# A change to a kernel

A Trainium2 kernel in raw Bass. Each change is traced through the code before it is run; then its result is given, and at the end why.

## The inputs

From the reference program:

~~~python
D_MODEL = 1024
BATCH = 1
SEQ = 512
DEPTH = 2
N_MEM = 256
NORM_EPS = 1e-6
ROPE_THETA = 500000.0
HEAD_DIM = 64
ROT_DIM = HEAD_DIM // 4
BLOCK = 128
LRU_WIDTH = D_MODEL
LRU_HEADS = 4
LRU_HEAD_DIM = LRU_WIDTH // LRU_HEADS
CONV_WIDTH = 4
LRU_C = 8.0
B_HEADS = 8
B_WIDTH = B_HEADS * HEAD_DIM
DILATED_PATTERN = ((128, 1), (512, 4), (2048, 16))
C_HEADS = 16
C_KV_HEADS = 2
C_WINDOW = 128
C_Q_WIDTH = C_HEADS * HEAD_DIM
C_KV_WIDTH = C_KV_HEADS * HEAD_DIM
C_QKV = C_Q_WIDTH + 2 * C_KV_WIDTH
XA_HEADS = 4
XA_HEAD_DIM = 128
XA_WIDTH = XA_HEADS * XA_HEAD_DIM
D_FF = -(-8 * D_MODEL // (3 * 256)) * 256
AB_IN = 2 * LRU_WIDTH + 3 * B_WIDTH
AB_SPLITS = (LRU_WIDTH, 2 * LRU_WIDTH, 2 * LRU_WIDTH + B_WIDTH, 2 * LRU_WIDTH + 2 * B_WIDTH)
AB_OUT = LRU_WIDTH + B_WIDTH
N_EVEN = (DEPTH + 1) // 2
N_ODD = DEPTH // 2
NEG = -1e30
kernel_name = "hybrid_rglru_dilated_swa_sink_block"
~~~

The reference program's inputs, by name, type and shape:

~~~text
x: float32 [1, 512, 1024]
mem: float32 [1, 256, 1024]
mix_norm: float32 [2, 1024]
ab_w_in: float32 [1, 1024, 3584]
lru_conv_w: float32 [1, 4, 1024]
lru_conv_b: float32 [1, 1024]
lru_wa: float32 [1, 4, 256, 256]
lru_ba: float32 [1, 4, 256]
lru_wx: float32 [1, 4, 256, 256]
lru_bx: float32 [1, 4, 256]
lru_lambda: float32 [1, 1024]
ab_w_out: float32 [1, 1536, 1024]
c_w_qkv: float32 [1, 1024, 1280]
c_b_qkv: float32 [1, 1280]
c_sinks: float32 [1, 16]
c_w_out: float32 [1, 1024, 1024]
c_b_out: float32 [1, 1024]
xa_norm: float32 [2, 1024]
xa_mem_norm: float32 [2, 1024]
xa_wq: float32 [2, 1024, 512]
xa_wkv: float32 [2, 1024, 1024]
xa_wo: float32 [2, 512, 1024]
ffn_norm: float32 [2, 1024]
ffn_w_gate_up: float32 [2, 1024, 5632]
ffn_w_down: float32 [2, 2816, 1024]
final_norm: float32 [1024]
~~~

## The kernel

This version passes the check below. Parts that the changes do not touch are left out, as marked.

~~~python
import concourse.bass as bass
from concourse import mybir
from contextlib import ExitStack
F32 = mybir.dt.float32
F32R = mybir.dt.float32r
ALU = mybir.AluOpType
ACT = mybir.ActivationFunctionType
AX = mybir.AxisListType
P = 128
T = 512
D = 1024
DB = D // P
# ... lines 13 to 18 left out
HD = 64
# ... lines 20 to 29 left out
QUADS = (CHUNK[0] - 2 * PLAIN, CHUNK[1])
PAIRS0 = {(0, 0): PLAIN, (0, 1): CHUNK[0] // 2, (1, 0): 11 + PLAIN, (1, 1): 11 + CHUNK[0] // 2}
QUAD0 = {(0, 0): 0, (0, 1): QUADS[0], (1, 0): sum(QUADS), (1, 1): sum(QUADS) + QUADS[0]}
QHALF = T // 2
Z_SLOT = {1: 0, 2: 2, 3: 7, 4: 3, 5: 4, 6: 5, 7: 6}
# ... lines 35 to 39 left out
for _l in (0, 1):
    if _l:
        STAGES += [("qkv_q0", 1, 4), ("qkv_kv", 1, 2), ("window", 2, 4), ("out1", 2, 4)]
    STAGES += [(f"xq{_l}", 1, 4), (f"xattn{_l}", 2, 2), (f"xo{_l}", 2, 2),
               (f"up{_l}0", PLAIN, 4), (f"quads{_l}0", QUADS[0], 0), (f"down{_l}0", 2, CHUNK[0] // 2),
# ... lines 45 to 65 left out
ROT = HD // 4
# ... lines 67 to 86 left out
def counts(lead, window, last=None):
    table, value = {}, 0
    for l in (0, 1):
        for c in (0, 1):
            order = [(0, i) for i in lead]
            for n in range(QUADS[c]):
                in_order = last if last and n + 1 == QUADS[c] else window
                order += [(n + later, i) for later, i in in_order if n + later < QUADS[c] and (n + later, i) not in order]
            for n, i in order:
                value += 1
                table[QUAD0[l, c] + n, i] = value
    return table
DONE = counts((1,), ((0, 5), (0, 2), (0, 6), (0, 3), (0, 7), (1, 1), (0, 4)), ((0, 5), (0, 6), (0, 2), (0, 7), (0, 3), (0, 4)))
# ... lines 100 to 106 stand in the diff
                t_width=MB * BANK, values=[(j, BANK * j, 0, T, j == 0) for j in range(MB)], width=TB * M)
def window_plan():
    chunks = ((0, 1), (2, 3))
    first = [max(i - 1, 0) for i in range(TB)]
# ... lines 111 to 121 left out
def trunk(nc, x, mem, w_in, w_gates, w_out0, w_qkv, w_out1, xa_wq, xa_wkv, xa_wo, w_gate_up, w_down,
          vectors, gains, mask0, mask1, rope_cos, rope_sin, identity, out):
    ctx = ExitStack()
    with ctx:
        base = 16512
        top = [base]
        def at(name, shape, dt, offset):
            return nc.alloc_sbuf_tensor_at(name, shape, dt, offset=offset)
        def zone(nbytes):
            top[0] += nbytes
# ... lines 132 to 142 stand in the diff
        z_lo = at("z_lo", [P, DB, T], F32R, z_zl)
        raw = at("raw", [P, SLOTS, 2, 512], F32, z_raw)
        w_hi = at("w_hi", [P, SLOTS, 2, 512], F32R, z_wh)
        w_lo = at("w_lo", [P, SLOTS, 2, 512], F32R, z_raw)
# ... lines 147 to 154 left out
        ff_g = at("ff_g", [P, 2, T], F32, z_y)
        ff_u = at("ff_u", [P, 2, T], F32, z_y + 4096)
# ... lines 157 to 159 left out
        mem_x0 = at("mem_x0", [P, DB, M], F32, z_v)
        mem_sq = at("mem_sq", [P, DB, M], F32, z_y + 8192)
        q0 = at("q0", [P, 4, T], F32, z_q)
        qx_hi, qx_lo = at("qx_hi", [P, 4, T], F32R, z_v), at("qx_lo", [P, 4, T], F32R, z_q)
        mk_hi, mk_lo = at("mk_hi", [P, XH, M], F32R, z_k), at("mk_lo", [P, XH, M], F32R, z_mk)
        mv_hi, mv_lo = at("mv_hi", [P, MB, 512], F32R, z_k + 4096), at("mv_lo", [P, MB, 512], F32R, z_mv)
        xpad = [at(f"xpad{i}", [P, T + CONV], F32, z_k + 2080 * i) for i in range(2)]
        k0 = at("k0", [P, 4, T], F32, z_k)
        k1 = at("k1", [P, 2, T], F32, z_k)
        m1 = at("m1", [P, 2 * TB * P], F32, z_k + 4096)
# ... lines 170 to 172 left out
        v0 = at("v0", [P, TB, 512], F32, z_v)
        k1_in = at("k1_in", [P, T], F32, z_v)
        v1_t = at("v1_t", [P, T], F32, z_v + 2048)
        v1 = at("v1", [P, TB, P], F32, z_v + 4096)
        mk = at("mk", [P, XH, M], F32, z_mk)
        mv = at("mv", [P, MB, 512], F32, z_mv)
        gate_i = at("gate_i", [P, 2, T], F32, z_mk)
        lru_d = at("lru_d", [P, 4, T], F32, z_mk)
        y_in = at("y_in", [P, 2, T], F32, z_mv)
        zf_hi, zf_lo = f_hi[:, 4:12, :], f_lo[:, 4:12, :]
        zq = at("zq", [P, 8, 4, QHALF], F32, z_zh)
        zq_lo = at("zq_lo", [P, 8, 4, QHALF], F32R, z_zh)
        zq_hi = at("zq_hi", [P, 7, 4, QHALF], F32R, z_q)
        quad_raw = at("quad_raw", [P, SLOTS, 4, 2 * P], F32, z_raw)
        quad_raw_lo = at("quad_raw_lo", [P, SLOTS, 4, 2 * P], F32R, z_raw)
        quad_hi = at("quad_hi", [P, 8, 4, P], F32R, z_wh)
# ... lines 189 to 194 stand in the diff
        sq = at("sq", [P, 2, T], F32, z_const)
        acc = at("acc", [P, T], F32, z_const + 4096)
        rstd = at("rstd", [P, T], F32, z_const + 6144)
# ... lines 198 to 206 left out
        cos_t = at("cos_t", [P, T], F32, z_small + 544)
# ... lines 208 to 213 left out
        assert z_small + 6240 <= nc.sbuf_usable_end, (z_small + 6240, nc.sbuf_usable_end)
        ps = ctx.enter_context(nc.psum_tensor("ps", [P, 8, BANK], F32))
        flat = ps[:, :, :].rearrange("p b n -> p (b n)")
        def bank(group, m):
            return (group % 2) * 4 + m
        def quad_block(q, i, j, lo=False):
            return (quad_raw_lo if lo else quad_raw)[:, 2 * (q % 2) + i - 1, :, P * (j - 1):P * j]
# ... lines 221 to 226 left out
        def kind_lo(q, i):
            if i in (1, 2):
                return quad_block(q, i, 1, True)
            if i == 3:
                return quad_block(q, 2, 2, True)
# ... lines 232 to 241 stand in the diff
            return [(l, c) for l in (0, 1) for c in (0, 1)]
        AFTER_RUN = {UNIT0[f"down{l}{c}"] + j: (QUAD0[l, c] + QUADS[c], j) for l, c in runs() for j in range(SLOTS)}
        def last_unit_done(eng, l, c):
# ... lines 245 to 253 left out
        def sem(name):
            return ctx.enter_context(nc.semaphore(name))
# ... lines 256 to 269 left out
        s_free = [sem("s_banks_free0"), sem("s_banks_free1")]
# ... lines 271 to 273 left out
        s_ff_prod, s_ff_hi, s_ff_lo = sem("s_ff_prod"), sem("s_ff_hi"), sem("s_ff_lo")
        s_zs = sem("s_z_scaled")
        s_zqh, s_zql = sem("s_quad_z_hi"), sem("s_quad_z_lo")
# ... lines 277 to 282 stand in the diff
        s_acc = sem("s_acc")
        s_ach, s_acl = sem("s_acc_hi"), sem("s_acc_lo")
        s_zh = sem("s_z_hi")
# ... lines 286 to 316 left out
        for name in ("xattn0", "xattn1"):
# ... lines 318 to 320 left out
            a["prob"] = [at(f"prob_{name}{i}", [P, a["width"]], F32, z_zh + 4 * a["width"] * i) for i in range(3)]
            z_turned = z_zh + 12 * a["width"]
# ... lines 323 to 325 left out
            assert z_turned + 16 * a["t_width"] <= z_raw
# ... lines 327 to 333 left out
        mx["prob"] = [at(f"prob_mixer{n}", [P, mx["width"]], F32, o)
                      for n, o in enumerate(early + early[:2] + [z_zh + 4 * wide, z_zh + 5 * wide])]
# ... lines 336 to 380 left out
        def free_needed(group):
            return 4 * (group // 2)
        block = ctx.enter_context(nc.Block())
        @block.sync
        def _(sp):
# ... lines 386 to 389 left out
            def unit(u, parts):
                u_static = seen[0]
                seen[0] += 1
                if u_static in AFTER_RUN:
                    quads, j = AFTER_RUN[u_static]
                    sp.wait_ge(s_p, DONE[quads - 2 + j // 2, 3])
                elif u_static >= SLOTS:
                    sp.wait_ge(s_used, u - SLOTS + 2)
                for lo, hi, src in parts:
                    sp.dma_start(raw[:, u_static % SLOTS, :, lo:hi], src).then_inc(s_raw[u_static % SLOTS], 32 // len(parts))
# ... lines 400 to 415 left out
            def ff(l, c):
# ... lines 417 to 425 left out
                for n in range(QUADS[c]):
                    q = QUAD0[l, c] + n
                    col = f0 + 256 * (n // 2 + (0 if c else PLAIN)) + D_FF * (n % 2)
                    for half in range(2):
# ... lines 430 to 432 left out
                        elif half == 0:
                            sp.wait_ge(s_p, DONE[q - 2, 1])
                            sp.wait_ge(s_v, SUMMED[q - 2, 3])
                        else:
                            sp.wait_ge(s_p, DONE[q - 2, 3])
# ... lines 438 to 460 left out
            sp.dma_start(cos_t[:], rope_cos).then_inc(s_rope, 16)
# ... lines 462 to 524 left out
        def _(pool):
# ... lines 526 to 550 left out
            def high_part(u, slot, u_static=None):
                if u_static in AFTER_RUN:
                    quads, j = AFTER_RUN[u_static]
                    pool.wait_ge(s_p, DONE[quads - 1, (5, 2, 3, 4)[j]])
# ... lines 555 to 568 left out
            for side in range(2):
                c = slice(256 * side, 256 * side + 256)
                pool.wait_ge(s_raw_first[side], 16)
# ... lines 572 to 621 left out
        def _(pe):
# ... lines 623 to 629 left out
            def group(g_static, g, u0_static, u0, units, rhs, done, n=T, before=None, hook=None, first=0, last=None,
                      attention_told=False, only=False, hook_at=None, hooks={}):
                for j in range(first, units if last is None else last):
# ... lines 633 to 635 left out
                    if j == 0:
                        if g_static >= 2:
                            pe.wait_ge(s_free[g_static % 2], 4 * (g_static // 2) + (g - g_static) * 2)
                    pe.wait_ge(s_lo, u0 + j + 1)
                    half = (u0_static + j) % SLOTS
                    for x_, (m, kk) in enumerate(order):
# ... lines 642 to 648 left out
                        hi, lo = rhs(k)
# ... lines 650 to 681 left out
            def stage(name, units, rhs, done, ready=None, norm=None, first=0):
                g0, u0, ng = GROUP0[name], UNIT0[name], GROUPS[name]
# ... lines 684 to 696 left out
                rest, at_g, at_u = ng - 1, g0 + 1, u0 + units
# ... lines 698 to 710 left out
            def ahead(name, units, rhs, done, ready, told=True):
                g0, u0 = GROUP0[name], UNIT0[name]
                return lambda j: group(g0, g0, u0, u0, units, rhs, done, before=ready, first=j, last=j + 1,
                                       attention_told=told)
            def norm_sum(norm, g):
# ... lines 716 to 719 left out
                pe.wait_ge(s_free[g % 2], free_needed(g))
# ... lines 721 to 738 left out
            def memory_sum(norm, g):
                pe.wait_ge(s_ms, 5)
                pe.wait_ge(s_free[g % 2], free_needed(g))
# ... lines 742 to 746 left out
            def z(k):
                return z_hi[:, k, :], z_lo[:, k, :]
            def f(k):
# ... lines 750 to 760 stand in the diff
                    pe.matmul(o, whi, zh, start=start and k == 0, stop=False, skip_group_check=True)
                    pe.matmul(o, whi, zl, start=False, stop=False, skip_group_check=True)
                    ins = pe.matmul(o, wlo, zh, start=False, stop=k == 3, skip_group_check=True)
                ins.then_inc(s_p, 1)
            def quads(l, c):
                g0, n_quads = GROUP0[f"quads{l}{c}"], QUADS[c]
                def first_product(n):
                    pe.wait_ge(s_free[(g0 + n) % 2], free_needed(g0 + n))
                    quad_product(l, QUAD0[l, c] + n, 1, home(g0, n, 1), True)
                first_product(0)
# ... lines 771 to 780 stand in the diff
                        pe.wait_ge(s_cp, COPIED[q, "u2"])
                        quad_product(l, q, 7, a, False)
# ... lines 783 to 795 stand in the diff
                g = GROUP0[a["name"]]
                pe.wait_ge(s_free[g % 2], free_needed(g))
                def scores(n):
# ... lines 799 to 839 left out
                pe.wait_ge(s_free[(g + 1) % 2], free_needed(g + 1))
# ... lines 841 to 903 left out
            def values_by_token():
                g, u0 = GROUP0["in_v"], UNIT0["in_v"]
                pe.wait_ge(s_free[g % 2], free_needed(g))
# ... lines 907 to 938 left out
            def mixer_turns(p, e, c):
                n = 2 * p + e
                k = 3 * n + c
                if k == 0:
                    pe.wait_ge(s_free[(GROUP0["mixer"] + 1) % 2], free_needed(GROUP0["mixer"] + 1))
# ... lines 944 to 987 left out
            pe.wait_ge(s_free[GROUP0["mixer"] % 2], free_needed(GROUP0["mixer"]))
# ... lines 989 to 1004 left out
            for l in (0, 1):
                if l:
# ... lines 1007 to 1009 left out
                    pe.wait_ge(s_free[g % 2], free_needed(g))
# ... lines 1011 to 1069 left out
                    def turn_v1():
                        pe.wait_ge(s_free[(GROUP0["window"] + 1) % 2], free_needed(GROUP0["window"] + 1))
# ... lines 1072 to 1077 left out
                    pe.wait_ge(s_free[GROUP0["window"] % 2], free_needed(GROUP0["window"]))
# ... lines 1079 to 1168 left out
            def turn_residual(half):
                pe.wait_ge(s_free[(last_g + half) % 2], free_needed(last_g + half))
# ... lines 1171 to 1203 left out
        def _(dve):
# ... lines 1205 to 1219 left out
            def residual(norm, done, bias=None, group0=0, norm_next=True, units=(), between=None):
# ... lines 1221 to 1242 left out
                for m in range(DB if done else 0):
# ... lines 1244 to 1250 left out
                    dve.nop().then_inc(s_free[b // 4], 1)
                    if norm_next:
                        dve.nop().then_inc(s_h, 1)
# ... lines 1254 to 1330 left out
            def attention(a, l):
# ... lines 1332 to 1356 left out
                dve.nop().then_inc(s_free[GROUP0[f"xq{l}"] % 2], 4)
# ... lines 1358 to 1382 left out
                dve.nop().then_inc(s_free[(GROUP0[a["name"]] + 1) % 2], 4)
# ... lines 1384 to 1390 left out
            dve.nop().then_inc(s_sp_e, 1)
# ... lines 1392 to 1405 left out
            dve.nop().then_inc(s_rstd, 1)
# ... lines 1407 to 1418 left out
            for m0_ in (0, 4):
                for i in range(6):
                    m = m0_ + i
                    if i < 4:
# ... lines 1423 to 1425 left out
                        dve.nop().then_inc(s_xp, 1)
# ... lines 1427 to 1432 left out
            def qk_scaled(x_, name):
                for t in range(4):
                    scaled(x_[:, t, :], GROUP0[name], t, TOLD[name] + t + 1)
                    dve.nop().then_inc(s_qk, 1)
# ... lines 1437 to 1439 left out
            def gated(m):
                dve.wait_ge(s_gate, m + 1)
                dve.tensor_tensor(xc[:, m, :], gate_i[:, m % 2, :], xc[:, m, :], ALU.mult).then_inc(s_gx, 1)
# ... lines 1443 to 1532 left out
            for s in range(STEPS + 6):
# ... lines 1534 to 1540 left out
                if s == STEPS:
# ... lines 1542 to 1544 left out
                    dve.nop().then_inc(s_free[GROUP0["mixer"] % 2], 4)
# ... lines 1546 to 1563 left out
            dve.nop().then_inc(s_free[(GROUP0["mixer"] + 1) % 2], 4)
            residual("xa0", "out0", group0=GROUP0["out0"], units=(UNIT0["out0"] + 6, UNIT0["xq0"]))
            for l in (0, 1):
                if l:
                    one_over_rms("mix1")
                    wn_unit = UNIT0["window"]
                    def qkv1(dst, group, m, free=1):
                        scaled(dst, GROUP0[group], m, TOLD[group] + m + 1, free)
                        dve.nop().then_inc(s_qkv1, 1)
                    def q_tile(m):
                        dve.wait_ge(s_q1_done, m - 3)
                        link(dve.tensor_tensor(q1[:, m, :], ps[:, wn["k_banks"][m % 2], :], rstd[:], ALU.mult))
                        dve.nop().then_inc(s_qkv1, 1)
# ... lines 1577 to 1673 left out
                    dve.nop().then_inc(s_free[GROUP0["window"] % 2], 4)
# ... lines 1675 to 1690 left out
                    dve.nop().then_inc(s_free[(GROUP0["window"] + 1) % 2], 4)
# ... lines 1692 to 1698 left out
                up0, g0 = UNIT0[f"up{l}0"], GROUP0[f"up{l}0"]
                low_to(up0 + 6)
                def plain_gate(i):
                    n = PLAIN * l + i
                    for p in range(2):
                        dve.wait_ge(s_ff, 4 * n + p + 1)
                        dve.tensor_tensor(ff_g[:, p, :], ps[:, bank(g0 + i, p), :], rstd[:], ALU.mult).then_inc(s_ff_gate, 1)
                def plain_up(i):
                    n = PLAIN * l + i
                    for p in range(2):
                        dve.wait_ge(s_ff, 4 * n + p + 3)
                        dve.tensor_tensor(ff_u[:, p, :], ps[:, bank(g0 + i, 2 + p), :], rstd[:], ALU.mult).then_inc(s_ff_up, 1)
                    dve.wait_ge(s_ff_gate, 2 * n + 2)
                    dve.wait_ge(s_ff_up, 2 * n + 2)
                    dve.nop().then_inc(s_free[(g0 + i) % 2], 4)
                def plain_product(i):
                    n = PLAIN * l + i
                    for p in range(2):
                        dve.wait_ge(s_ff_silu, 2 * n + p + 1)
                        dve.tensor_tensor(ff_u[:, p, :], ff_g[:, p, :], ff_u[:, p, :], ALU.mult).then_inc(s_ff_prod, 1)
                def plain_low(i):
                    n = PLAIN * l + i
                    for p in range(2):
                        dve.wait_ge(s_ff_hi, 2 * n + p + 1)
                        dve.tensor_tensor(f_lo[:, 2 * i + p, :], ff_u[:, p, :], f_hi[:, 2 * i + p, :].bitcast(F32),
# ... lines 1724 to 1734 left out
                def z_low(kinds):
                    for i in kinds:
                        dve.wait_ge(s_zqh, 7 * l + Z_HIGHS.index(i) + 1)
                        dve.tensor_tensor(zq_lo[:, Z_SLOT[i]].rearrange("p a n -> p (a n)"),
                                          zq[:, Z_SLOT[i]].rearrange("p a n -> p (a n)"),
                                          zq_hi[:, i - 1].rearrange("p a n -> p (a n)").bitcast(F32),
                                          ALU.subtract).then_inc(s_zql, 1)
                def weight_sum(q, i):
                    if q >= 2:
                        dve.wait_ge(s_p, DONE[q - 2, (5, 6, 7, 4)[i - 1]])
# ... lines 1745 to 1757 left out
                def weight_low(q, i):
                    dve.wait_ge(s_wh, HIGH[q, i])
                    dve.tensor_tensor(kind_lo(q, i), kind_full(q, i), kind_hi(i).bitcast(F32), ALU.subtract).then_inc(s_wl, 1)
# ... lines 1761 to 1769 left out
                    weight_low(q, 3)
                    weight_low(q, 7)
                def quads(c, rest, later):
# ... lines 1773 to 1791 stand in the diff
                        dve.wait_ge(s_q_hi, 2 * r + (1 if p else 2))
                        dve.tensor_tensor(f_lo[:, tile, :], ff_u[:, p, :], f_hi[:, tile, :].bitcast(F32),
# ... lines 1794 to 1806 stand in the diff
                            weight_low(q + 1, 1)
                        if n:
# ... lines 1809 to 1815 stand in the diff
                            dve.wait_ge(s_ff_lo, 2 * PAIRS0[l, 0])
                        if not more:
                            weight_low(q, 7)
# ... lines 1819 to 1824 left out
                            weight_sum(q + 1, 3)
                            weight_low(q, 4)
                        else:
# ... lines 1828 to 1846 stand in the diff
                low_to(up0 + 7)
                plain_up(0)
                z_scaled(range(4))
# ... lines 1850 to 1854 left out
                z_sum(4, 1, 3, ALU.add)
# ... lines 1856 to 1872 left out
                quad_begin(QUAD0[l, 0])
# ... lines 1874 to 1879 left out
                residual("mix1", f"down{l}0", group0=GROUP0[f"down{l}0"], norm_next=False,
                         units=(down0 + CHUNK[0] // 2, down0 + CHUNK[0]), between=lambda: quad_begin(QUAD0[l, 1]))
# ... lines 1882 to 1892 left out
            dve.tensor_scalar(small[:, 8:12], small[:, 0:4], 1.0 / D, EPS, ALU.mult, ALU.add).then_inc(s_mean, 1)
# ... lines 1894 to 1901 left out
        def _(act):
            def weight_high(u):
                act.wait_ge(s_raw[u % SLOTS], 32 * (u // SLOTS + 1))
                if u == 0:
                    act.activation(w_hi[:, 0, 1], raw[:, 0, 1], ACT.Copy).then_inc(s_hi, 1)
                else:
                    act.activation(w_hi[:, u % SLOTS], raw[:, u % SLOTS], ACT.Copy).then_inc(s_hi, 1)
            def residual(norm):
                def high(dst, m):
                    act.activation(dst[:, m, :], h[:, m, :], ACT.Identity, scale=v(f"g_{norm}", m)).then_inc(s_zh, 1)
# ... lines 1912 to 1936 left out
                if norm in SPLIT:
                    act.wait_ge(s_acc, NORM[norm] + 1)
                    act.activation(acc_hi[:], acc[:], ACT.Copy).then_inc(s_ach, 1)
                if norm == "mix0":
                    act.wait_ge(s_tok_sum, 1)
                    act.activation(rms_tok[:, 0:TB], ps[:, bank(GROUP0["in_x"] + 1, 2), 0:TB], ACT.Sqrt, bias=v("eps"),
                                   scale=1.0 / D).then_inc(s_tok_rms, 1)
                    weight_high(FIRST_UNITS - 1)
                    act.wait_ge(s_sum, NORM[norm] + 1)
                    act.activation(rstd[:], ps[:, bank(GROUP0["in_x"] + 1, 3), :], ACT.Copy).then_inc(s_rms, 1)
                    return
                act.wait_ge(s_sum, NORM[norm] + 1)
                if norm[:2] == "xa":
                    act.activation(rms_q[:, TB:], ps[:, rms_bank[norm], 0:TB], ACT.Sqrt, bias=v("eps"),
                                   scale=1.0 / D).then_inc(s_rms, 1)
                    return
                act.activation(sq[:, 0, :], ps[:, rms_bank[norm], :], ACT.Sqrt, bias=v("eps"),
                               scale=1.0 / D).then_inc(s_rms, 1)
# ... lines 1955 to 1963 left out
            def memory_root():
                act.wait_ge(s_ms, 6)
                b = bank(GROUP0["gates"], 2)
                act.activation(mem_rstd[:], ps[:, b, 0:M], ACT.Sqrt, bias=v("eps"), scale=1.0 / D).then_inc(s_ms, 1)
                act.activation(small[:, 2:4], ps[:, b + 1, 0:MB], ACT.Sqrt, bias=v("eps"), scale=1.0 / D).then_inc(s_ms, 1)
            def memory_high(l, tiles=range(DB)):
                act.wait_ge(s_mem, 16 * (l + 1))
                for m in tiles:
                    act.activation(mem_hi[l][:, m, :], (mem_x0, mem_x1)[l][:, m, :], ACT.Identity,
                                   scale=v(f"g_mem{l}", m)).then_inc(s_mh, 1)
            def output(a, tile, k):
                act.wait_ge(a["s_head"], a["before"] + tile + 1)
                act.activation(f_hi[:, k, :], ps[:, a["o_banks"][tile % 2], :], ACT.Copy).then_inc(a["s_o_hi"], 1)
            def attention(a, l):
                def exps(n):
# ... lines 1979 to 1988 left out
                    act.nop().then_inc(a["s_read"], 1)
                def turned(n):
# ... lines 1991 to 1993 left out
                    for half in range(2):
                        t0 = (a["bank"](4) + half) * BANK
                        act.activation(a["prob_th"][n % 3][:, BANK * half:BANK * (half + 1)], flat[:, t0:t0 + BANK],
                                       ACT.Copy).then_inc(s_pth, 1)
                def values_high(t):
                    act.wait_ge(a["s_filler"], MB * l + t + 1)
                    act.activation(mv_hi[:, t, :], ps[:, a["o_banks"][t], :], ACT.Copy, scale=small[:, t:t + 1]).then_inc(s_xh, 1)
                act.activation(root[:], v("eps"), ACT.Exp)
                act.wait_ge((mx, wn)[l]["s_filled"], XH)
                for b in range(2):
                    act.activation(mk_hi[:, 2 * b:2 * b + 2, :].rearrange("p a n -> p (a n)"),
                                   mk[:, 2 * b:2 * b + 2, :].rearrange("p a n -> p (a n)"), ACT.Copy).then_inc(s_xh, 1)
                name, g = f"xq{l}", GROUP0[f"xq{l}"]
                for t in range(4):
                    act.wait_ge(s_done, TOLD[name] + t + 1)
                    act.activation(qx_hi[:, t, :], ps[:, bank(g, t), :], ACT.Copy).then_inc(s_xh, 1)
# ... lines 2010 to 2014 left out
                act.nop().then_inc(s_free[GROUP0[a["name"]] % 2], 4)
# ... lines 2016 to 2031 left out
            for m0_ in (0, 4):
                for i in range(5):
                    m = m0_ + i
                    if i < 4:
                        act.wait_ge(s_xp, m + 1)
                        act.activation(xc[:, m, :], xpad[m % 2][:, 0:T], ACT.Identity, bias=v("conv_b", m),
                                       scale=v("conv_w", m)).then_inc(s_c0, 1)
                    if m == DB - 1:
                        memory_root()
                    if i >= 1:
                        act.wait_ge(s_xc, m)
                        act.activation(f_hi[:, m - 1, :], xc[:, m - 1, :], ACT.Copy).then_inc(s_xch, 1)
# ... lines 2044 to 2055 left out
            for hd in range(LRU_HEADS):
# ... lines 2057 to 2066 left out
                act.nop().then_inc(s_free[g % 2], 4)
# ... lines 2068 to 2070 left out
            for m in range(DB):
# ... lines 2072 to 2075 left out
                act.activation(lru_r[:, m, :], lru_r[:, m, :], ACT.Tanh, scale=small[:, 56:64][:, m:m + 1]).then_inc(s_at, 1)
# ... lines 2077 to 2081 left out
            for t in range(TB):
                act.wait_ge(s_done, TOLD["in_v"] + t + 1)
                act.activation(v0[:, t, :], ps[:, bank(g_v, t), :], ACT.Copy,
                               scale=rms_tok[:, TB + t:TB + t + 1]).then_inc(s_v0, 1)
            act.wait_ge(s_v0, TB)
            act.nop().then_inc(s_free[g_v % 2], 4)
# ... lines 2088 to 2090 left out
            def rec_high(m):
                act.wait_ge(s_rec, m + 1)
                act.activation(f_hi[:, m, :], xc[:, m, :], ACT.Copy).then_inc(s_rech, 1)
            def mixer_exps(s):
                p, c = divmod(s, 3)
                for e in range(2):
                    act.wait_ge(mx["s_max"], 2 * s + e + 1)
                    for i in mx["chunks"][c]:
                        prob = mx["prob"][2 * p + e][:, mx["start"][i]:mx["start"][i] + P * (i + 1)]
                        ins = act.activation(prob, prob, ACT.Exp, bias=stat0[:, p % 3, 1, TB * e + i:TB * e + i + 1],
                                             scale=-1.0, accum_out=stat0[:, p % 3, 2, TB * e + i:TB * e + i + 1])
                ins.then_inc(mx["s_exp"], 1)
            def mixer_copied(p, e, c):
# ... lines 2104 to 2110 left out
                act.activation(mx["prob_t"][n][:, c0:c0 + w], ps[:, mx["t_banks"][(3 * n + c) % 2], 0:w],
                               ACT.Copy).then_inc(mx["s_pt_act"], 1)
# ... lines 2113 to 2128 left out
            for l in (0, 1):
                if l:
# ... lines 2131 to 2147 left out
                    def window_exps(p, c):
                        st = stat0[:, p % 3]
                        for e in range(2):
# ... lines 2151 to 2155 left out
                            for i in wn["chunks"][c]:
                                prob = wn["prob"][n][:, wn["start"][i]:wn["start"][i] + wn["wide"][i]]
                                ins = act.activation(prob, prob, ACT.Exp, bias=st[:, 1, TB * e + i:TB * e + i + 1],
                                                     scale=-1.0, accum_out=st[:, 2, TB * e + i:TB * e + i + 1])
                        ins.then_inc(wn["s_exp"], 1)
                    def window_copied(p, e):
# ... lines 2162 to 2166 left out
                        act.activation(wn["prob_t"][n][:, c0:c0 + w], ps[:, wn["t_banks"][1], 0:w],
                                       ACT.Copy).then_inc(wn["s_pt_act"], 1)
# ... lines 2169 to 2184 left out
                    act.activation(v1[:, :, :].rearrange("p a n -> p (a n)"), ps[:, wn["t_banks"][0], :],
                                   ACT.Copy).then_inc(s_v1, 1)
# ... lines 2187 to 2235 left out
                def plain_silu(i):
                    n = PLAIN * l + i
                    for p in range(2):
                        act.wait_ge(s_ff_gate, 2 * n + p + 1)
                        act.activation(ff_g[:, p, :], ff_g[:, p, :], ACT.Silu).then_inc(s_ff_silu, 1)
                def plain_high(i):
                    n = PLAIN * l + i
                    for p in range(2):
                        act.wait_ge(s_ff_prod, 2 * n + p + 1)
                        act.activation(f_hi[:, 2 * i + p, :], ff_u[:, p, :], ACT.Copy).then_inc(s_ff_hi, 1)
                def z_high(i):
# ... lines 2247 to 2250 left out
                    act.activation(zq_hi[:, i - 1].rearrange("p a n -> p (a n)"),
                                   zq[:, Z_SLOT[i]].rearrange("p a n -> p (a n)"), ACT.Copy).then_inc(s_zqh, 1)
                def weight_high(c, n, i):
                    q = QUAD0[l, c] + n
                    if n:
                        act.wait_ge(s_p, DONE[q - 1, i])
# ... lines 2257 to 2261 left out
                    else:
                        act.wait_ge(s_v, SUMMED[q, {5: 1, 6: 2, 7: 3, 4: 4}[i]])
                    act.activation(kind_hi(i), kind_full(q, i), ACT.Copy).then_inc(s_wh, 1)
# ... lines 2265 to 2277 stand in the diff
                        act.activation(copied[:, 0, :], home(qg, n, 1), ACT.Copy).then_inc(s_cp, 1)
                    def copy_third_sum(n):
                        act.wait_ge(s_p, DONE[QUAD0[l, c] + n, 7])
                        act.activation(home(qg, n, 3), home(qg, n, 1), ACT.Copy).then_inc(s_cp, 1)
                    def f_high(n, p):
                        r = (QUAD0[l, c] + n) // 2
                        tile = 2 * (PAIRS0[l, c] - 11 * l - sum(CHUNK[:c]) // 2 + n // 2) + p
                        act.wait_ge(s_q_prod, 2 * r + (1 if p else 2))
                        act.activation(f_hi[:, tile, :], ff_u[:, p, :], ACT.Copy).then_inc(s_q_hi, 1)
# ... lines 2287 to 2307 stand in the diff
                        copy_second_sum(n)
                        if n == 0:
                            later()
                        if more:
# ... lines 2312 to 2323 stand in the diff
                plain_high(0)
                for i in Z_HIGHS[1:]:
                    z_high(i)
# ... lines 2327 to 2346 left out
            for t in range(TB):
                row_squares(1, t)
                act.wait_ge(s_sq, len(NORMS) * DB + TB + t + 1)
                act.activation(small[:, 12 + t:13 + t], small[:, TB + t:TB + t + 1], ACT.Sqrt, bias=small[:, 8 + t:9 + t],
                               scale=1.0 / D).then_inc(s_rms, 1)
                act.wait_ge(s_gained, t + 1)
                act.wait_ge(s_rstd, len(NORMS) + t + 1)
                act.activation(y_out[:, t, 0:BANK], y_out[:, t, 0:BANK], ACT.Copy,
                               scale=small[:, 16 + t:17 + t]).then_inc(s_fin_o[0], 1)
# ... lines 2356 to 2379 left out
def kernel(**inputs):
# ... lines 2381 to 2386 left out
    side = np.concatenate([np.arange(ROT, HD), np.arange(ROT), np.arange(HD, P)])
# ... lines 2388 to 2410 left out
~~~

## The check

Each version is built for the chip and then run in the instruction-level simulator with its race detector on. The run must end, and the outputs must be finite and agree with the reference within bounds. A version can fail by a data race, a semaphore race, a deadlock, NaN or inf, wrong values, a read of memory that it has not written, or a refusal by the build. The simulator fills memory that was never written with NaN and refuses most reads of bytes that still belong to an earlier tile.

## Change 1, to the kernel above

~~~diff
--- before.py
+++ after.py
@@ -100,7 +100,7 @@
 SUMMED = counts((1, 2, 4, 3), ((1, 1), (1, 2), (1, 4), (1, 3)))
 HIGH = counts((1, 5, 2, 6, 3, 7), ((0, 3), (1, 1), (0, 7), (0, 4), (1, 5), (1, 2), (1, 6)))
 LOW = counts((1, 5, 2, 6, 3, 7), ((0, 6), (1, 1), (0, 3), (0, 7), (0, 4), (1, 5), (1, 2)))
-COPIED = counts(("c1",), ((0, "c5"), (0, "u2"), (0, "u3"), (1, "c1")))
+COPIED = counts(("zero", "c1"), ((0, "c5"), (0, "u2"), (0, "u3"), (1, "zero"), (1, "c1")))
 def xattn_plan():
     return dict(scores=[(i, 0, M, M * i) for i in range(TB)], reduces=[(0, TB, M)], probs=[(M * i, M) for i in range(TB)],
                 turns=[(M * i + P * j, BANK * j + P * i) for j in range(MB) for i in range(TB)],
@@ -132,11 +132,11 @@
             return top[0] - nbytes
         z_h = zone(4 * DB * T)
         z_zh, z_zl = zone(4 * DB * T), zone(4 * DB * T)
+        z_q, z_k, z_v = zone(8192), zone(8192), zone(8192)
+        z_mk, z_mv = zone(4096), zone(4096)
         z_raw, z_wh = zone(SLOTS * 4096), zone(SLOTS * 4096)
         z_fh, z_fl = zone(4 * CHUNK[0] * T), zone(4 * CHUNK[0] * T)
         z_x, z_y = zone(4 * DB * T), zone(4 * DB * T)
-        z_q, z_k, z_v = zone(8192), zone(8192), zone(8192)
-        z_mk, z_mv = zone(4096), zone(4096)
         z_const = zone(0)
         h = at("h", [P, DB, T], F32, z_h)
         z_hi = at("z_hi", [P, DB, T], F32R, z_zh)
@@ -189,6 +189,9 @@
         quad_v = at("quad_v", [P, 2, 4, 4, P], F32, z_x)
         quad_v_lo = at("quad_v_lo", [P, 2, 4, 4, P], F32R, z_x)
         copied = at("copied", [P, 2, QHALF], F32, z_mv)
+        apart = at("apart", [P, 2, QHALF], F32, z_mv + 2048)
+        z_both = at("z_both", [P, 64, QHALF], F32R, z_zh)
+        assert z_q - z_zh == 32 * 4 * QHALF
         gain = at("gain", [P, D], F32, z_y + 8192)
         row_sq = at("row_sq", [P, 2 * TB, BANK], F32, z_zh)
         y_out = at("y_out", [P, TB, D], F32, z_zl)
@@ -232,10 +235,13 @@
             return quad_v_lo[:, q % 2, {5: 0, 6: 1, 7: 2, 4: 3}[i]]
         def kind_hi(i):
             return quad_hi[:, KIND_SLOT[i]]
-        def home(g, n, i):
-            return ps[:, bank(g + n, i), 0:QHALF]
-        def bank_pair(g, n, i):
-            return ps[:, bank(g + n, i):bank(g + n, i) + 2, 0:QHALF]
+        def home(g, n, i, side=0):
+            return ps[:, bank(g + n, i), QHALF * side:QHALF * side + QHALF]
+        def bank_pair(g, n, i, side=0):
+            return ps[:, bank(g + n, i):bank(g + n, i) + 2, QHALF * side:QHALF * side + QHALF]
+        def low_and_high(i, k):
+            lo, hi = 4 * Z_SLOT[i] + k, 32 + 4 * (i - 1) + k
+            return z_both[:, lo:hi + 1:hi - lo, :]
         def halves(tile):
             return tile.rearrange("p (a n) -> p a n", a=2)
         def runs():
@@ -277,6 +283,7 @@
         s_qraw = [sem(f"s_quad_raw{i}") for i in range(SLOTS)]
         s_v, s_wh, s_wl = sem("s_weight_sums"), sem("s_quad_weight_hi"), sem("s_quad_weight_lo")
         s_p, s_cp, s_c = sem("s_products"), sem("s_copied"), sem("s_quarters")
+        s_apart = sem("s_high_products_apart")
         s_q_silu, s_q_prod, s_q_hi = sem("s_quad_silu"), sem("s_quad_prod"), sem("s_quad_f_hi")
         s_h = sem("s_h")
         s_sq = sem("s_sq")
@@ -750,11 +757,19 @@
                 return f_hi[:, k, :], f_lo[:, k, :]
             def zf(k):
                 return zf_hi[:, k, :], zf_lo[:, k, :]
-            def quad_product(l, q, i, o, start):
-                first_of_layer = q == QUAD0[l, 0]
-                if first_of_layer:
+            def quad_ready(l, q, i):
+                if q == QUAD0[l, 0]:
                     pe.wait_ge(s_zql, 7 * l + Z_LOWS.index(i) + 1)
                 pe.wait_ge(s_wl, LOW[q, i])
+            def quad_product_apart(l, q, i, both, o):
+                quad_ready(l, q, i)
+                for k in range(4):
+                    pe.matmul(both, kind_hi(i)[:, k, :], low_and_high(i, k), start=False, stop=False, skip_group_check=True)
+                    ins = pe.matmul(o, kind_lo(q, i)[:, k, :], zq_hi[:, i - 1, k, :], start=False, stop=k == 3,
+                                    skip_group_check=True)
+                ins.then_inc(s_p, 1)
+            def quad_product(l, q, i, o, start):
+                quad_ready(l, q, i)
                 for k in range(4):
                     whi, wlo = kind_hi(i)[:, k, :], kind_lo(q, i)[:, k, :]
                     zh, zl = zq_hi[:, i - 1, k, :], zq_lo[:, Z_SLOT[i], k, :]
@@ -771,10 +786,11 @@
                 for n in range(n_quads):
                     q = QUAD0[l, c] + n
                     b, a, d = home(g0, n, 0), home(g0, n, 1), home(g0, n, 2)
+                    b_wide, a_wide = ps[:, bank(g0 + n, 0), :], ps[:, bank(g0 + n, 1), :]
                     quad_product(l, q, 5, d, True)
                     pe.wait_ge(s_cp, COPIED[q, "c1"])
                     if n + 1 < n_quads:
-                        quad_product(l, q, 2, b, False)
+                        quad_product_apart(l, q, 2, b_wide, b)
                         quad_product(l, q, 6, a, False)
                         pe.wait_ge(s_cp, COPIED[q, "c5"])
                         quad_product(l, q, 3, d, False)
@@ -783,13 +799,13 @@
                         first_product(n + 1)
                     else:
                         quad_product(l, q, 6, a, False)
-                        quad_product(l, q, 2, b, False)
+                        quad_product_apart(l, q, 2, b_wide, b)
                         pe.wait_ge(s_cp, COPIED[q, "u2"])
                         quad_product(l, q, 7, a, False)
                         pe.wait_ge(s_cp, COPIED[q, "c5"])
                         quad_product(l, q, 3, d, False)
                     pe.wait_ge(s_cp, COPIED[q, "u3"])
-                    quad_product(l, q, 4, a, False)
+                    quad_product_apart(l, q, 4, a_wide, a)
             def z_ready(norm):
                 return lambda k: pe.wait_ge(s_zl, NORM[norm] * DB + k + 1)
             def attention(a, l, fill, next_unit):
@@ -1773,19 +1789,23 @@
                     qg, n_quads = GROUP0[f"quads{l}{c}"], QUADS[c]
                     down0 = UNIT0[f"down{l}{c}"]
                     def free(n):
+                        dve.wait_ge(s_c, 2 * (QUAD0[l, c] + n) + 2)
+                        dve.nop().then_inc(s_free[(qg + n) % 2], 4)
+                    def first_tile(n):
+                        ff = ff_u if n % 2 else ff_g
+                        dve.wait_ge(s_apart, QUAD0[l, c] + n + 1)
+                        dve.tensor_tensor(halves(ff[:, 0, :]), bank_pair(qg, n, 0), apart[:], ALU.add).then_inc(s_c, 1)
+                    def second_tile(n):
                         q = QUAD0[l, c] + n
-                        if n % 2 == 0:
-                            dve.wait_ge(s_q_silu, 2 * (q // 2) + 2)
-                        else:
-                            dve.wait_ge(s_q_prod, 2 * (q // 2) + 2)
-                        dve.wait_ge(s_c, q + 1)
-                        dve.nop().then_inc(s_free[(qg + n) % 2], 4)
-                    def product_first_tile(n):
-                        r = (QUAD0[l, c] + n) // 2
-                        dve.wait_ge(s_q_silu, 2 * r + 2)
-                        dve.wait_ge(s_p, DONE[QUAD0[l, c] + n, 4])
-                        dve.tensor_tensor(halves(ff_u[:, 0, :]), halves(ff_g[:, 0, :]), bank_pair(qg, n, 0),
-                                          ALU.mult).then_inc(s_q_prod, 1)
+                        ff = ff_u if n % 2 else ff_g
+                        dve.wait_ge(s_p, DONE[q, 3])
+                        dve.wait_ge(s_cp, COPIED[q, "u3"])
+                        dve.tensor_tensor(halves(ff[:, 1, :]), bank_pair(qg, n, 2), copied[:], ALU.add).then_inc(s_c, 1)
+                    def gated(n, p):
+                        q = QUAD0[l, c] + n
+                        dve.wait_ge(s_c, 2 * q + 2 - p)
+                        dve.wait_ge(s_q_silu, 2 * (q // 2) + 2 - p)
+                        dve.tensor_tensor(ff_u[:, p, :], ff_g[:, p, :], ff_u[:, p, :], ALU.mult).then_inc(s_q_prod, 1)
                     def f_low(n, p):
                         r = (QUAD0[l, c] + n) // 2
                         tile = 2 * (PAIRS0[l, c] - 11 * l - sum(CHUNK[:c]) // 2 + n // 2) + p
@@ -1794,13 +1814,12 @@
                                           ALU.subtract).then_inc(s_ff_lo, 1)
                     for n in range(n_quads):
                         q, up, more = QUAD0[l, c] + n, n % 2, n + 1 < n_quads
-                        ff = ff_u if up else ff_g
-                        if n and not up:
-                            product_first_tile(n - 1)
                         if n:
                             weight_low(q, 6)
                         if more:
                             weight_sum(q + 1, 1)
+                        if n:
+                            first_tile(n - 1)
                         if n == 0:
                             rest()
                         if more:
@@ -1809,7 +1828,7 @@
                             weight_low(q, 3)
                             free(n - 1)
                         if n and not up:
-                            f_low(n - 1, 0)
+                            gated(n - 1, 0)
                         if c == 0 and n == 0:
                             dve.wait_ge(s_ff_prod, 2 * PLAIN * (l + 1))
                         if c == 0 and n == 1:
@@ -1828,19 +1847,17 @@
                             low_to(down0 + 2)
                         if more:
                             weight_low(q + 1, 5)
+                            if n and not up:
+                                f_low(n - 1, 0)
                             weight_low(q + 1, 2)
-                        dve.wait_ge(s_p, DONE[q, 3])
-                        dve.wait_ge(s_cp, COPIED[q, "u3"])
-                        dve.tensor_tensor(halves(ff[:, 1, :]), bank_pair(qg, n, 2), copied[:], ALU.add).then_inc(s_c, 1)
+                        second_tile(n)
                         if n == 0:
                             later()
                         if up:
-                            r = q // 2
-                            dve.wait_ge(s_c, q + 1)
-                            dve.wait_ge(s_q_silu, 2 * r + 1)
-                            dve.tensor_tensor(ff_u[:, 1, :], ff_g[:, 1, :], ff_u[:, 1, :], ALU.mult).then_inc(s_q_prod, 1)
+                            gated(n, 1)
                             f_low(n, 1)
-                    product_first_tile(n_quads - 1)
+                    first_tile(n_quads - 1)
+                    gated(n_quads - 1, 0)
                     free(n_quads - 1)
                     f_low(n_quads - 1, 0)
                 plain_gate(0)
@@ -2265,13 +2282,21 @@
                 def quads(c, rest, later):
                     qg, n_quads = GROUP0[f"quads{l}{c}"], QUADS[c]
                     def copy_first(n):
+                        act.wait_ge(s_free[(qg + n) % 2], free_needed(qg + n))
+                        act.activation(home(qg, n, 0, 1), cos_t[:, 0:QHALF], ACT.Copy, scale=0.0).then_inc(s_cp, 1)
                         act.wait_ge(s_p, DONE[QUAD0[l, c] + n, 1])
                         act.activation(home(qg, n, 0), home(qg, n, 1), ACT.Copy).then_inc(s_cp, 1)
+                    def copy_apart(n):
+                        q = QUAD0[l, c] + n
+                        act.wait_ge(s_p, DONE[q, 4])
+                        if q:
+                            act.wait_ge(s_c, 2 * q)
+                        act.activation(apart[:], bank_pair(qg, n, 0, 1), ACT.Copy).then_inc(s_apart, 1)
                     def copy_fifth(n):
                         q = QUAD0[l, c] + n
                         act.wait_ge(s_p, DONE[q, 5])
                         if q:
-                            act.wait_ge(s_c, q)
+                            act.wait_ge(s_c, 2 * q - 1)
                         act.activation(copied[:, 1, :], home(qg, n, 2), ACT.Copy).then_inc(s_cp, 1)
                     def copy_second_sum(n):
                         act.wait_ge(s_p, DONE[QUAD0[l, c] + n, 6])
@@ -2287,21 +2312,22 @@
                     copy_first(0)
                     for n in range(n_quads):
                         q, up, more = QUAD0[l, c] + n, n % 2, n + 1 < n_quads
-                        if up:
-                            act.wait_ge(s_p, DONE[q - 1, 4])
-                            act.activation(halves(ff_g[:, 0, :]), bank_pair(qg, n - 1, 0), ACT.Silu).then_inc(s_q_silu, 1)
                         if n:
+                            copy_apart(n - 1)
                             weight_high(c, n, 3)
                         if more:
                             weight_high(c, n + 1, 1)
-                        if n and not up:
-                            f_high(n - 1, 0)
+                        if up:
+                            act.wait_ge(s_c, 2 * q)
+                            act.activation(ff_g[:, 0, :], ff_g[:, 0, :], ACT.Silu).then_inc(s_q_silu, 1)
                         copy_fifth(n)
                         if n == 0:
                             rest()
                         if n:
                             weight_high(c, n, 7)
                         weight_high(c, n, 4)
+                        if n and not up:
+                            f_high(n - 1, 0)
                         if more:
                             weight_high(c, n + 1, 5)
                             weight_high(c, n + 1, 2)
@@ -2312,12 +2338,13 @@
                             weight_high(c, n + 1, 6)
                         copy_third_sum(n)
                         if not up:
-                            act.wait_ge(s_c, q + 1)
+                            act.wait_ge(s_c, 2 * q + 1)
                             act.activation(ff_g[:, 1, :], ff_g[:, 1, :], ACT.Silu).then_inc(s_q_silu, 1)
                         if more:
                             copy_first(n + 1)
                         if up:
                             f_high(n, 1)
+                    copy_apart(n_quads - 1)
                     f_high(n_quads - 1, 0)
                 plain_silu(0)
                 z_high(1)
~~~

### Trace

1. The diff, hunk by hunk.
- `COPIED`: a new "zero" entry before each "c1", on `s_cp`.
- Zones: `z_q, z_k, z_v, z_mk, z_mv` move directly behind `z_zl`; the total is unchanged.
- New names `apart` (at `z_mv + 2048`) and `z_both` (F32R, 64 × 256 from `z_zh`), plus an assert.
- `home` and `bank_pair` gain `side`; `low_and_high` is a two-row view of `z_both`.
- New semaphore `s_apart`.
- PE: `quad_ready` and `quad_product_apart`; products 2 and 4 write whole banks 0 and 1 of the group, `start=False`.
- DVE: `free`, `first_tile`, `second_tile`, `gated`; `s_c` now counts two per quad; `f_low(n - 1, 0)` moves later.
- ACT: a zero write in `copy_first`, new `copy_apart`, Silu on `ff_g` in SBUF, `f_high(n - 1, 0)` moves later.

2. Layout. `z_zh` and `z_zl` are 4·8·512 = 16384 bytes each, so `z_q - z_zh` = 32768 = 32·4·256 and the assert holds. A row of `z_both` is 1024 bytes. Row `4*Z_SLOT[i]+k` is `zq_lo[:, Z_SLOT[i], k]`, and row `32+4*(i-1)+k` is `zq_hi[:, i-1, k]`. For i=2, k=0 the rows are 8 and 36; for i=4, k=3 they are 15 and 47. The step 28·256 = 7168 or 32·256 = 8192 elements is below 32768 and stays inside the 64-row tensor. The moving operand is 512 columns, one bank. The bytes are written as `zq_lo` by DVE and `zq_hi` by ACT, both F32R. `quad_ready` waits on `s_zql`, and `z_low` itself waits on `s_zqh`, so both halves are ordered before the read.

3. `s_cp` count. The first quad's ACT order is zero, c1, c5, u2, u3, then zero and c1 of quad 1. `counts` gives 1, 2, 3, 4, 5, 6, 7, which matches. For the last quad the `(1, …)` entries are dropped, as `copy_first(n + 1)` is under `if more`.

4. Bank 0, right half. Is it defined before product 2? ACT writes `home(qg, n, 0, 1)` after `act.wait_ge(s_free[...], free_needed(qg + n))`. The source `cos_t` is loaded under `s_rope`; the wait for it lies in lines left out, on DVE, and ACT follows it through later waits on DVE such as that on `s_rot`. PE waits `COPIED[q, "c1"]`, one count after "zero" on ACT's FIFO queue. The Trainium skill, "PSUM — Partial Sum Buffer", states that zero is the one seed that is right whether the written-bit is set or clear. The left half receives c1 + whi·zl + wlo·zh and the right half whi·zh, so the split is right. The left half needs set bits; the diff adds no `start=True` on bank 0.

5. Bank 1, right half. Nothing zeroes it: does product 4 add onto stale data? `first_product(n)` issues `quad_product(..., 1, home(g0, n, 1), True)`. By the same page a first matmul clears the bits of the whole 2 KiB bank on the quadrants written, here all four. Products 1, 6 and 7 set only columns 0–255. Product 4 with k=0 therefore overwrites columns 256–511 and adds on 0–255; k=1..3 add on both. The sum is right, and the stale bits this leaves on bank 1 are cleared by the next `start=True`.

6. `s_c` order on DVE, for q0 = 0. Trip 0 issues `second_tile(0)` → 1. Trip 1 issues `first_tile(0)` → 2, then `second_tile(1)` → 3. So second(q) = 2q+1 and first(q) = 2q+2, and the tail `first_tile(n_quads - 1)` keeps this across chunks.
- `free(n)` waits 2q+2, which covers both tiles.
- `gated(n, 1)` waits 2q+1 and `gated(n, 0)` waits 2q+2. Their Silu counts are 2r+1 for p=1 and 2r+2 for p=0, matching ACT's order: tile 1 at the even quad, tile 0 at the odd one.
- `copy_fifth` waits 2q−1 = second(q−1), the last reader of `copied`.
- The tile-0 Silu at odd q waits 2q = first(q−1); the tile-1 Silu waits 2q+1.

7. Reuse of `apart`. `copy_apart(q)` waits `s_c >= 2q` = first(q−1), the previous reader. `first_tile(q)` waits `s_apart >= q+1`, which carries `DONE[q, 4]` through ACT. The old alias `y_in` at `z_mv` belongs to the mixer and `mv` to attention, both upstream of the products that `DONE[q, 4]` counts. Written by ACT and read by DVE in turn, the buffer is ordered.

8. Bank collisions. ACT reads banks 0 and 1 in `copy_apart` after product 4; DVE reads them only after `s_apart`. `free` waits for first(q), hence for ACT's read too. The zero write to bank 0 of group n+1 waits on the same `s_free` value as PE's `first_product`, which writes bank 1. `first_tile` has one PSUM input and one SBUF input, which is legal, and the zero write is fp32.

9. Write-after-read on `ff_g[:, 0]`. `first_tile(2)`, issued in trip 3, overwrites what `gated(1, 0)` read in trip 2. Its wait on `s_apart` ≥ 3 follows, on ACT, `f_high(1, 0)` of trip 2, which waits `s_q_prod >= 2r+2`, the increment of that `gated`. That wait closes it. `second_tile(2)` writes `ff_g[:, 1]` after `gated(1, 1)`; DVE's `f_low(1, 1)` waited on `s_q_hi`, downstream of it.

10. Write-after-read on `ff_u`. Does `first_tile(3)` in trip 4 overrun `f_low(1, 0)` of trip 2? After `f_low(1, 0)` DVE issues `weight_low(3, 2)`, whose `s_wl` increment gates product 2 of quad 3, then `DONE[3, 4]` and `s_apart`. VectorE's queue is FIFO and the increment fires on completion; the removed `product_first_tile` write relied on a like chain. For n=0, `first_tile(0)` comes after `dve.wait_ge(s_ff_prod, 2 * PLAIN * (l + 1))` in trip 0, and `first_tile(1)` after the `s_ff_lo` wait in trip 1. In chunk 1, `ff_g[:, 0]` follows the tail `f_low`, which waited on `s_q_hi`.

11. Deadlock, trip n ≥ 1. ACT `copy_apart(n−1)` needs product 4 of q−1, which needs u3 and `LOW[q−1, 4]`, both issued in trip n−1. DVE `weight_low(q, 6)` needs a high part from ACT's trip n−1. `weight_high(n+1, 5)` needs `weight_sum(q+1, 1)`, which DVE issues before `first_tile`. The Silu needs `first_tile(n−1)`, already released by `copy_apart`. `free(n−1)` follows `weight_low(q, 3)`. ACT's `copy_first(n+1)` comes at the end of the trip and needs that `free`, which depends on nothing later on ACT. `f_high(n−1, 0)` needs `gated(n−1, 0)`, whose Silu ran a trip earlier. `f_low(n−1, 0)` follows `weight_low(q+1, 5)`, and ACT issues `f_high` before that high part. The tail order `copy_apart`, `first_tile`, `gated`, `f_high`, `f_low` has no cycle. The position of ACT's `copy_first(0)` against the earlier frees depends on lines left out; `DONE[q, 1]`, awaited at the same place, implies the same `s_free` value.

12. Is `f_low(n − 1, 0)` skipped under `if more`? It applies to even n only. `QUADS` is (6, 10), so the last quad is odd, and every even n has `more` true.

13. Weighing. No fault follows from the printed lines. The riskiest new access is the full-bank accumulate of product 4 onto the unzeroed right half of bank 1, closed by `quad_product(l, QUAD0[l, c] + n, 1, home(g0, n, 1), True)`. The residual risks are the F32R aliasing through `z_both` at build time and the indirectly ordered reuse of `ff_u`. The forecast is a pass.

Verdict before the run: it passes the check (chance of passing: 72 in 100).

### Result

The version read memory that it had not written, or went out of bounds.

~~~text
RuntimeError: Attempt to read data for sbuf tensor z_both_108 (id: 65) accessed memory that's potentially conflicting with
  - zq_lo_99 (line 129, 
~~~

## Trying a fix

The message refuses a read through `z_both_108` (id 65) of bytes held by `zq_lo_99`; line 129 is the `alloc_sbuf_tensor_at` return inside `at`, and the text is cut there. `z_low` writes the low parts through `zq_lo` and `z_high` the high parts through `zq_hi`. The added `z_both = at(...)` makes a third tensor over both, which nothing writes. `quad_product_apart` then reads it through `low_and_high`, so the bytes still belong to other tensors, however well the semaphores order them. `zq_hi` holds the second row of the pair and would fail likewise. One tensor has to own writes and reads. Making both names slices of `z_both` mends every user, including the narrow products; a copy would need space and another wait.

~~~diff
--- before.py
+++ after.py
@@ -182,6 +182,6 @@
         zf_hi, zf_lo = f_hi[:, 4:12, :], f_lo[:, 4:12, :]
         zq = at("zq", [P, 8, 4, QHALF], F32, z_zh)
-        zq_lo = at("zq_lo", [P, 8, 4, QHALF], F32R, z_zh)
-        zq_hi = at("zq_hi", [P, 7, 4, QHALF], F32R, z_q)
+        z_both = at("z_both", [P, 16, 4, QHALF], F32R, z_zh)
+        zq_lo, zq_hi = z_both[:, 0:8, :, :], z_both[:, 8:15, :, :]
         quad_raw = at("quad_raw", [P, SLOTS, 4, 2 * P], F32, z_raw)
         quad_raw_lo = at("quad_raw_lo", [P, SLOTS, 4, 2 * P], F32R, z_raw)
@@ -191,5 +191,4 @@
         copied = at("copied", [P, 2, QHALF], F32, z_mv)
         apart = at("apart", [P, 2, QHALF], F32, z_mv + 2048)
-        z_both = at("z_both", [P, 64, QHALF], F32R, z_zh)
         assert z_q - z_zh == 32 * 4 * QHALF
         gain = at("gain", [P, D], F32, z_y + 8192)
@@ -241,6 +240,6 @@
             return ps[:, bank(g + n, i):bank(g + n, i) + 2, QHALF * side:QHALF * side + QHALF]
         def low_and_high(i, k):
-            lo, hi = 4 * Z_SLOT[i] + k, 32 + 4 * (i - 1) + k
-            return z_both[:, lo:hi + 1:hi - lo, :]
+            lo, hi = Z_SLOT[i], 8 + i - 1
+            return z_both[:, lo:hi + 1:hi - lo, k, :]
         def halves(tile):
             return tile.rearrange("p (a n) -> p a n", a=2)
@@ -1752,7 +1751,7 @@
                     for i in kinds:
                         dve.wait_ge(s_zqh, 7 * l + Z_HIGHS.index(i) + 1)
-                        dve.tensor_tensor(zq_lo[:, Z_SLOT[i]].rearrange("p a n -> p (a n)"),
+                        dve.tensor_tensor(zq_lo[:, Z_SLOT[i], :, :].rearrange("p a n -> p (a n)"),
                                           zq[:, Z_SLOT[i]].rearrange("p a n -> p (a n)"),
-                                          zq_hi[:, i - 1].rearrange("p a n -> p (a n)").bitcast(F32),
+                                          zq_hi[:, i - 1, :, :].rearrange("p a n -> p (a n)").bitcast(F32),
                                           ALU.subtract).then_inc(s_zql, 1)
                 def weight_sum(q, i):
@@ -2266,5 +2265,5 @@
                     else:
                         act.wait_ge(s_zs, 12 * l + DB + {5: 1, 7: 2, 6: 3, 3: 4}[i])
-                    act.activation(zq_hi[:, i - 1].rearrange("p a n -> p (a n)"),
+                    act.activation(zq_hi[:, i - 1, :, :].rearrange("p a n -> p (a n)"),
                                    zq[:, Z_SLOT[i]].rearrange("p a n -> p (a n)"), ACT.Copy).then_inc(s_zqh, 1)
                 def weight_high(c, n, i):
~~~

Both halves are now written and read through `z_both`, at the same addresses: slots 0 to 7 start at `z_zh`, slot 8 at `z_q`. The pairs are slots 2 and 9 for product 2 and 3 and 11 for product 4. No count or space total changes. The in-place change from `zq` to the low part keeps its old form. Remaining risks are the re-slicing at build and a fault in PSUM or ordering that this early stop hid. A pass is likelier than not. Chance of passing: 77 in 100.

The patched version passed the check.

The pass confirms that the operand of product 2 and product 4 may be read once `zq_lo` and `zq_hi` are slices of `z_both`; the patched version was not run on a chip. Addresses, dtypes, counts and waits stay as they were, so the patch quiets the check over a program that does the same, and no part of the change is given up. The three edits that add `:, :` to an index were not tested alone.

## Why change 1 failed

The deciding rule comes from the check and the message, not from a skill page: the simulator refuses most reads of bytes that another tensor's write still holds. Before the change, `zq` and `zq_lo` already shared `z_zh`, but `quad_product` read `zq_lo` and `zq_hi` under the names that had written them. By the code only the checker objects: `pe.wait_ge(s_zql, ...)` already ordered these bytes. A chip was not run.

The trace in hindsight. Step 2 went wrong. It states "The bytes are written as `zq_lo` by DVE and `zq_hi` by ACT, both F32R", then closes with "both halves are ordered before the read". Its rows (8 and 36, 15 and 47) and steps (7168, 8192) recount correctly, but it took a matching address, dtype and wait to be enough. It never asked which instruction writes under the name `z_both`. The check's sentence on bytes of an earlier tile decides that case.

Step 13 says "No fault follows from the printed lines", which the run refutes. It did list the "F32R aliasing through `z_both`" as a risk, but "at build time": the build accepted it and the simulator refused the read. The PSUM and semaphore lines weighed in steps 3 to 12 stand unchanged in the patched version, which passed.

To carry over. When a change adds an `at(...)` tensor over the offsets of existing tensors so that one operand can span them, look for an instruction that writes under the new name before its first read. If the writers keep the old names, the simulator refuses most such reads even though addresses and waits are right.
